# A change to a kernel

A Trainium2 kernel in Tile. Each change is traced through the code before it is run; then its result is given, and at the end why.

## The inputs

From the reference program:

~~~python
D_MODEL = 1024
BATCH = 1
SEQ = 2048
DEPTH = 1
DEC_BATCH = 1
DEC_SEQ = 32
PAST_LEN = 1024
CHUNK = 64
SB_HEADS = 8
SB_HEAD_DIM = 64
SB_WIDTH = SB_HEADS * SB_HEAD_DIM
SB_BLOCK = 128
RW_HEADS = 8
RW_HEAD_DIM = 64
RW_WIDTH = RW_HEADS * RW_HEAD_DIM
DECAY_LORA = 64
AAA_LORA = 64
GATE_LORA = 160
RW_SHIFT_WIDTH = 3 * RW_WIDTH + DECAY_LORA + AAA_LORA + GATE_LORA
PROJ_WIDTH = 3 * SB_WIDTH + RW_SHIFT_WIDTH
FFN_HIDDEN = -(-8 * D_MODEL // (3 * 256)) * 256
RMS_EPS = 1e-6
GN_EPS = 64e-5
DECAY_SCALE = math.exp(-0.5)
kernel_name = 'hybrid_stickbreak_rwkv7_stream_step'
_drawn_inputs = setup_inputs
def setup_inputs(seed: int = 0) -> dict:
    key = jax.random.key(seed)
    ks = jax.random.split(key, 26)
    nrm = lambda i, shape, scale: scale * jax.random.normal(ks[i], shape, jnp.float32)
    L = DEPTH
    return {
        'x_prompt': nrm(0, (BATCH, SEQ, D_MODEL), 1.0),
        'x_sample': nrm(1, (DEC_BATCH, DEC_SEQ, D_MODEL), 1.0),
        'cache_k': nrm(2, (L, DEC_BATCH, PAST_LEN, SB_HEADS, SB_HEAD_DIM), 1.0),
        'cache_v': nrm(3, (L, DEC_BATCH, PAST_LEN, SB_HEADS, SB_HEAD_DIM), 1.0),
        'state_wkv': nrm(4, (L, DEC_BATCH, RW_HEADS, RW_HEAD_DIM, RW_HEAD_DIM), 0.3),
        'state_shift': nrm(5, (L, DEC_BATCH, 1, RW_SHIFT_WIDTH), 1.0),
        'norm_mix_g': 1.0 + nrm(6, (L, D_MODEL), 0.02),
        'w_in': nrm(7, (L, D_MODEL, PROJ_WIDTH), D_MODEL ** -0.5),
        'mu_shift': jax.random.uniform(ks[8], (L, RW_SHIFT_WIDTH), jnp.float32),
        'w0': nrm(9, (L, RW_WIDTH), 0.5),
        'w_decay_up': nrm(10, (L, DECAY_LORA, RW_WIDTH), 0.1 * DECAY_LORA ** -0.5),
        'a0': nrm(11, (L, RW_WIDTH), 0.1),
        'w_aaa_up': nrm(12, (L, AAA_LORA, RW_WIDTH), 0.1 * AAA_LORA ** -0.5),
        'w_gate_up': nrm(13, (L, GATE_LORA, RW_WIDTH), GATE_LORA ** -0.5),
        'k_k': 0.85 + nrm(14, (L, RW_WIDTH), 0.02),
        'k_a': 1.0 + nrm(15, (L, RW_WIDTH), 0.02),
        'r_k': nrm(16, (L, RW_HEADS, RW_HEAD_DIM), 0.1),
        'ln_x_w': 1.0 + nrm(17, (L, RW_WIDTH), 0.02),
        'ln_x_b': nrm(18, (L, RW_WIDTH), 0.02),
        'w_out': nrm(19, (L, D_MODEL, D_MODEL), D_MODEL ** -0.5),
        'norm_ffn_g': 1.0 + nrm(20, (L, D_MODEL), 0.02),
        'w_gate': nrm(21, (L, D_MODEL, FFN_HIDDEN), D_MODEL ** -0.5),
        'w_up': nrm(22, (L, D_MODEL, FFN_HIDDEN), D_MODEL ** -0.5),
        'w_down': nrm(23, (L, FFN_HIDDEN, D_MODEL), FFN_HIDDEN ** -0.5),
        'norm_final_g': 1.0 + nrm(24, (D_MODEL,), 0.02),
    }
def setup_inputs(seed=0):
    import zlib
    import numpy as np
    out = dict(_drawn_inputs(seed))
    spreads = {}
    factors = {'w_decay_up': 5.176,
     'k_k': 64.0,
     'k_a': 2.72,
     'ln_x_w': 8.0,
     'ln_x_b': 8.0,
     'norm_ffn_g': 4.481,
     'norm_final_g': 8.138,
     'cache_k': 3.085}
    for name, (base, spread) in spreads.items():
        noise = np.random.default_rng([zlib.crc32(name.encode()), seed]).standard_normal(out[name].shape)
        drawn = base * np.exp(spread * noise) if base else spread * noise
        out[name] = jnp.asarray(drawn.astype(out[name].dtype))
    for name, factor in factors.items():
        out[name] = (out[name] * factor).astype(out[name].dtype)
    return out
~~~

## The kernel

This version passes the check below. Parts that the changes do not touch are left out, as marked.

~~~python
import math
from contextlib import ExitStack, contextmanager
import concourse.bass as bass
import concourse.tile as tile
from concourse import mybir
from concourse.masks import make_identity
from concourse._compat import with_exitstack
F32 = mybir.dt.float32
F32R = mybir.dt.float32r
AF = mybir.ActivationFunctionType
ALU = mybir.AluOpType
AX = mybir.AxisListType
PSUM = bass.MemoryType.PSUM
DRAM = bass.MemoryType.DRAM
P = 128
D = 1024
KT = D // P
# ... lines 18 to 21 left out
H = 8
# ... lines 23 to 27 left out
CH = 64
NCH = TP // CH
MX = 768
# ... lines 31 to 42 left out
def kernel_body(ctx: ExitStack, tc: tile.TileContext, x_prompt, x_sample, cache_k, cache_v,
# ... lines 44 to 49 left out
    PE, ACT, DVE, POOL, SP = nc.tensor, nc.scalar, nc.vector, nc.gpsimd, nc.sync
# ... lines 51 to 68 left out
    mixT_d = dp.tile([D, TT], F32, name="mixT_d")
    x1_d = dp.tile([1408, D], F32, name="x1_d")
    h2_d = dp.tile([TT - 1408, D], F32, name="h2_d")
    bc_d = {(g, i): dp.tile([384, 512], F32, name=f"bc{g}{i}_d") for g in (1, 2) for i in range(7)}
    const = ctx.enter_context(tc.tile_pool(name="const", bufs=1))
    ident = const.tile([P, P], F32, name="ident")
    make_identity(nc, ident)
    neghalf = const.tile([P, H], F32, name="neghalf")
    POOL.memset(neghalf, -0.5)
# ... lines 78 to 80 left out
    POOL.tensor_copy(identr, ident)
# ... lines 82 to 92 left out
    def rms_rstd(pool, ss, n, scale):
        r = pool.tile([P, 1], F32, tag="rstd", name="rstd", bufs=6)
        POOL.tensor_scalar(ss[:n], ss[:n], scale, 1e-6, ALU.mult, ALU.add)
        POOL.tensor_tensor(r[:n], ss[:n], neghalf[:n, 0:1], ALU.pow)
        return r
    with tc.tile_pool(name="pa0", bufs=1) as pe, tc.tile_pool(name="pa1", bufs=1) as pa, \
            tc.tile_pool(name="pa2", bufs=2) as pb, tc.tile_pool(name="pa3", bufs=1, side="right") as pr, \
            tc.tile_pool(name="psA", bufs=5, space=PSUM) as psA, \
            tc.tile_pool(name="psT", bufs=3, space=PSUM) as psT:
        def r4(name):
            return pe.tile([P, D], F32, tag="r4", name=name, bufs=2)
        def x4(name):
            return pr.tile([P, D], F32, tag="x", name=name, bufs=4)
        gb = pe.tile([P, D], F32, name="gb")
        xready = {}
        def prep_x(sb, T0, ti, n):
            xt = x4("xt")
            SP.dma_start(xt[:n], xP[T0 + ti * P:T0 + ti * P + n, :] if n == P else xS)
            ss = pb.tile([P, 1], F32, tag="ss", name="ss", bufs=6)
            junk = pe.tile([P, D], mybir.dt.bfloat16, tag="junk", name="junk", bufs=1)
            ACT.activation(junk[:n], xt[:n], AF.Square, accum_out=ss[:n])
            xready[sb, ti] = (xt, rms_rstd(pb, ss, n, 1.0 / D), n)
        def norm_x(sb, ti):
            xt, rstd, n = xready[sb, ti]
            if rstd is not None:
                DVE.scalar_tensor_tensor(xt[:n], xt[:n], rstd[:n], gb[:n], ALU.mult, ALU.mult)
                xready[sb, ti] = (xt, None, n)
            return xt
        for ti in range(2):
            prep_x(0, 0, ti, P)
            if ti == 1:
                SP.dma_start(gb, norm_mix_g.to_broadcast([P, D]))
        rows = r4("prow")[:, 0:P]
        DVE.memset(rows, 0.0)
        R_MU, R_ST, R_W0, R_A0, R_KK, R_KA, R_RK, R_PV, R_VE = 0, 15, 30, 34, 38, 42, 46, 50, 64
        cols = pe.tile([P, P], F32, name="pcols")
        def load_rows():
            SP.dma_start(rows[R_MU:R_MU + 14, :], mu_shift[0, 0:1792].rearrange("(r p) -> r p", p=P))
            SP.dma_start(rows[R_MU + 14:R_MU + 15, 0:32], mu_shift[0:1, 1792:1824])
            SP.dma_start(rows[R_ST:R_ST + 14, :], state_shift[0, 0, 0, 0:1792].rearrange("(r p) -> r p", p=P))
            SP.dma_start(rows[R_ST + 14:R_ST + 15, 0:32], state_shift[0, 0, 0:1, 1792:1824])
            for r0, src in ((R_W0, w0[0]), (R_A0, a0[0]), (R_KK, k_k[0]), (R_KA, k_a[0]),
                            (R_RK, r_k[0].rearrange("h d -> (h d)"))):
                SP.dma_start(rows[r0:r0 + 4, :], src.rearrange("(r p) -> r p", p=P))
        def load_cols():
            pcol = psT.tile([P, 512], F32, tag="tr", name="pcol")
            PE.transpose(pcol[:, 0:P], rows, ident)
            DVE.tensor_copy(cols, pcol[:, 0:P])
        def col(r):
            return cols[:, r:r + 1]
        shp = pa.tile([P, 15], F32, name="shp")
        shs = pa.tile([P, 15], F32, name="shs")
        DVE.memset(shp, 0.0)
        DVE.memset(shs, 0.0)
        prevc = pa.tile([P, 15], F32, name="prevc")
        DVE.memset(prevc, 0.0)
        mneg = pe.tile([P, MX + 2], F32, tag="df", name="mneg")[:, 0:P]
        POOL.memset(mneg, NEG)
        POOL.affine_select(mneg, mneg, [[1, P]], ALU.is_ge, 0.0, base=0, channel_multiplier=-1)
        POOL.tensor_copy(mnegr, mneg)
        for j in range(4):
            POOL.tensor_copy(mnegs[32 * j:32 * j + 32, :], mneg[0:32, 0:32])
        m64 = pe.tile([P, MX], mybir.dt.bfloat16, name="m64")
        mA = pe.tile([P, P], F32, name="mA")
        POOL.memset(mA, 1.0)
        for r in (0, 64):
            POOL.affine_select(mA[r:r + 64, 0:64], mA[r:r + 64, 0:64], [[1, 64]], ALU.is_gt, 0.0,
                               base=0, channel_multiplier=-1)
            POOL.affine_select(mA[r:r + 64, 64:128], mA[r:r + 64, 64:128], [[1, 64]], ALU.is_ge, 0.0,
# ... lines 162 to 172 stand in the diff
        wdec = pe.tile([P, 512], F32R, name="wdec")
        waaa = pe.tile([P, 512], F32R, name="waaa")
        wlow = pe.tile([P, 512], F32R, name="wlow")
        def low_rank_weights():
            for wt, src, r in ((wdec, w_decay_up[0], 0), (waaa, w_aaa_up[0], 64)):
                raw = r4("rawl")
                SP.dma_start(raw[0:64, 0:512], src)
                SP.dma_start(raw[64:128, 0:512], src)
                ACT.copy(wt, raw[:, 0:512])
                DVE.tensor_tensor(wlow[r:r + 64], raw[r:r + 64, 0:512], f32(wt[r:r + 64]), ALU.subtract)
        order = [("dwda", 0, W3 + 1536, P), ("dg", 0, W3 + 1664, P), ("dg2", 0, W3 + 1792, 32)]
        for c in range(4):
            for nm, base in (("k", W3 + 512), ("r", W3), ("q", 0), ("v", W3 + 1024), ("ka", 512), ("va", 1024)):
                order.append((nm, c, base + c * P, P))
        NG = len(order)
        early = [x for x in order if x[0] in ("dwda", "dg", "dg2", "k", "r", "v")]
        tailq = [x for x in order if x[0] in ("q", "ka", "va")]
        lastq = early[:3]
        for c in range(4):
            lastq += early[3 + 3 * c:6 + 3 * c] + tailq[c:c + 1]
        lastq += tailq[4:]
        orders = [order, order, lastq]
        jobs = [(sb, g) for sb in range(3) for g in range(NG)]
        later = []
        loaded, raws = {}, {}
        def load_raw(i):
            if i >= len(jobs):
                return
            _, _, c0, wd = orders[jobs[i][0]][jobs[i][1]]
            raw = pb.tile([P, KT, P], F32, tag="wraw", name="wraw", bufs=2)
            (ACT if i else SP).dma_start(raw[:, :, 0:wd], win[:, c0:c0 + wd].rearrange("(k p) c -> p k c", p=P))
            raws[i] = raw
        def load_w(i):
            if i >= len(jobs):
                return
            wd = orders[jobs[i][0]][jobs[i][1]][3]
            raw = raws.pop(i)
            wh = pb.tile([P, KT, P], F32R, tag="wh", name="wh", bufs=3)
            wl = pb.tile([P, KT, P], F32R, tag="wl", name="wl", bufs=3)
            split(wh[:, :, 0:wd], wl[:, :, 0:wd], raw[:, :, 0:wd], DVE)
            loaded[i] = (wh, wl)
        def defer(n, fn):
            later.append([n, fn])
        def run_deferred(which=None):
            for e in list(later if which is None else which):
                e[0] -= 1
                if e[0] <= 0:
                    later.remove(e)
                    e[1]()
        def superblock(sb, T0, NTILE):
            NP = NTILE * P
            NT = NP + (TS if sb == 0 else 0)
            WT = NP + (CH if sb == 0 else 0)
            NC = WT // CH
            NCP = NP // CH
            tiles = [(i * P, P) for i in range(NTILE)] + ([(NP, TS)] if sb == 0 else [])
            slices = [(0, 256), (256, NT)] if sb != 1 else [(0, 384), (384, NT)]
            ch0 = T0 // CH
            hh = pa.tile([P, KT, MX], F32R, tag="hh", name=f"hh{sb}")
            hl = pa.tile([P, KT, MX], F32R, tag="hl", name=f"hl{sb}")
            todo = list(enumerate(tiles))
            ahead = [2, 3] if sb == 0 else []
            def need(cols_):
                while todo and todo[0][1][0] < cols_:
                    ti, (t0, n) = todo.pop(0)
                    if (sb, ti) not in xready:
                        prep_x(sb, T0, ti, n)
                    xt = norm_x(sb, ti)
                    xready.pop((sb, ti))
                    if ti + 4 < len(tiles):
                        ahead.append(ti + 4)
                    for q in range(2):
                        pt = psT.tile([P, 4, P], F32, tag="tr", name="pt")
                        for k in range(4):
                            kt = 4 * q + k
                            PE.transpose(pt[:, k, 0:n], xt[:n, kt * P:(kt + 1) * P], ident[:n, :n])
# ... lines 249 to 252 left out
                while ahead:
                    ti = ahead.pop(0)
                    if (sb, ti) not in xready and ti in [t[0] for t in todo]:
                        prep_x(sb, T0, ti, tiles[ti][1])
            def tok_major(dst, src, copy):
                for q0 in range(0, len(tiles), 4):
                    pt = psT.tile([P, 4, P], F32, tag="tr", name="ptok")
                    m = min(q0 + 4, NTILE) - q0
                    for ti in range(q0, min(q0 + 4, len(tiles))):
                        t0, n = tiles[ti]
                        PE.transpose(pt[0:n, ti - q0, :], src[:, t0:t0 + n], ident)
# ... lines 264 to 267 left out
            def colgroup(w, wd, evac):
                wh, wl = w
                for si, (s0, s1) in enumerate(slices):
                    need(s1)
                    if sb == 0 and si == 1 and not later:
                        load_cols()
                    ps = psA.tile([P, 512], F32, tag="mm", name="mm")
                    i = 0
                    for a_, b_ in ((wh, hh), (wl, hh), (wh, hl)):
                        for kt in range(KT):
                            PE.matmul(ps[0:wd, 0:s1 - s0], a_[:, kt, 0:wd], b_[:, kt, s0:s1],
                                      start=i == 0, stop=i == 3 * KT - 1)
                            i += 1
                    evac(ps, s0, s1)
            def shift_group(w, ri, wd, dst):
                xp = pe.tile([P, MX + 2], F32, tag="xp", name="xp", bufs=2)
                ACT.copy(xp[0:wd, 0:1], prevc[0:wd, ri:ri + 1])
                def evac(ps, s0, s1):
                    e = min(s1, NP)
                    ACT.copy(xp[0:wd, 1 + s0:1 + e], ps[0:wd, 0:e - s0])
                    if s1 > NP:
                        ACT.copy(xp[0:wd, NP + 2:NP + 2 + TS], ps[0:wd, NP - s0:s1 - s0])
# ... lines 290 to 293 left out
                df = pe.tile([P, MX + 2], F32, tag="df", name="df")
# ... lines 295 to 297 left out
                DVE.scalar_tensor_tensor(dst[0:wd, 0:NP], df[0:wd, 0:NP], mu, xp[0:wd, 1:NP + 1],
                                         ALU.mult, ALU.add)
                if sb == 0:
                    ACT.copy(shs[0:wd, ri:ri + 1], xp[0:wd, NP + 1 + TS:NP + 2 + TS])
                    DVE.scalar_tensor_tensor(dst[0:wd, NP:NT], df[0:wd, NP + 1:NP + 1 + TS], mu,
                                             xp[0:wd, NP + 2:NP + 2 + TS], ALU.mult, ALU.add)
            def c3(t):
                return t[:, 0:WT].rearrange("p (c t) -> p c t", t=CH)
# ... lines 306 to 311 left out
            thst = pe.tile([P, MX], F32R, tag="thst", name="thst")
            dast = pe.tile([P, MX], F32R, tag="dast", name="dast")
            sgt = pe.tile([P, 2, MX], F32R, tag="KB", name="sgt")
            sgh, sgl = sgt[:, 0], sgt[:, 1]
            sg2 = pe.tile([P, 2, MX], F32R, tag="QR", name="sg2")[0:96, 0]
            bon = pa.tile([P, 6, H], F32, tag="bon", name="bon", bufs=2)
            live = {}
            def g_dwda(w, c):
                dwda = pe.tile([P, MX], F32, tag="t_a", name="dwda")
                shift_group(w, 12, P, dwda)
                th = pe.tile([P, MX], F32, tag="t_b", name="th")
# ... lines 323 to 328 left out
            def g_dg(w, c):
                dg = pe.tile([P, MX], F32, tag="av", name="dg")
                shift_group(w, 13, P, dg)
                ACT.activation(dg[:, 0:NT], dg[:, 0:NT], AF.Sigmoid)
                split(sgh[:, 0:NT], sgl[:, 0:NT], dg[:, 0:NT])
            def g_dg2(w, c):
                dg2 = pe.tile([P, MX], F32, tag="kk", name="dg2")
                shift_group(w, 14, 32, dg2)
                ACT.activation(dg2[0:32, 0:NT], dg2[0:32, 0:NT], AF.Sigmoid)
                split(sg2[0:32, 0:NT], sg2[32:64, 0:NT], dg2[0:32, 0:NT])
                ACT.copy(sg2[64:96, 0:NT], f32(sg2[0:32, 0:NT]))
                wgt = pr.tile([P, 2, MX], F32R, tag="hl6", name="wgt", bufs=1).rearrange("p a b -> p (a b)")
                wg = [wgt[:, i * 512:(i + 1) * 512] for i in range(3)]
                raw = r4("rawg")
                SP.dma_start(raw[:, 0:512], w_gate_up[0, 0:P, :])
                for r in (0, 32, 64):
                    SP.dma_start(raw[r:r + 32, 512:1024], w_gate_up[0, P:160, :])
                split(wg[0], wg[1], raw[:, 0:512])
                ACT.copy(wg[2][0:96], raw[0:96, 512:1024])
                DVE.tensor_tensor(wg[2][64:96], raw[64:96, 512:1024], f32(wg[2][64:96]), ALU.subtract)
                def gate():
                    for ti, (t0, n) in enumerate(tiles):
                        ps = psA.tile([P, 512], F32, tag="mm", name="gps")
                        for i, (a_, b_) in enumerate(((sgh, wg[0]), (sgl, wg[0]), (sgh, wg[1]),
                                                      (sg2, wg[2][0:96]))):
                            PE.matmul(ps[0:n], a_[:, t0:t0 + n], b_, start=i == 0, stop=i == 3)
                        gg = x4("gg0")
                        ACT.copy(gg[0:n, 0:512], ps[0:n])
                        tk = T0 + t0 if n == P else TP
                        SP.dma_start(g_d[tk:tk + n], gg[0:n, 0:512])
                defer(2, gate)
            def g_k(w, c):
                cs0 = c * P
                kr = pe.tile([P, MX], F32, tag="kr", name="kr")
                live["kr"] = kr
                shift_group(w, 4 + c, P, kr)
                def stage1():
                    sg = pe.tile([P, MX], F32, tag="t_a", name="sg")
                    av = pe.tile([P, MX], F32, tag="av", name="av")
                    for (s0, s1) in slices:
                        both = [(psA.tile([P, 512], F32, tag="mm", name="lora"), *x) for x in
                                ((wdec, thst, sg, R_W0, 0), (waaa, dast, av, R_A0, 64))]
                        for ps, wt, st, dst, r0, r in both:
                            PE.matmul(ps[:, 0:s1 - s0], wt[:, cs0:cs0 + P], st[:, s0:s1], start=True, stop=False)
                        for ps, wt, st, dst, r0, r in both:
                            PE.matmul(ps[:, 0:s1 - s0], wlow[r:r + 64, cs0:cs0 + P], st[r:r + 64, s0:s1],
                                      start=False, stop=True)
                        for ps, wt, st, dst, r0, r in both:
                            ACT.activation(dst[:, s0:s1], ps[:, 0:s1 - s0], AF.Sigmoid, bias=col(r0 + c))
                    if sb == 0:
                        for t in (kr, sg, av):
                            POOL.memset(t[:, NT:WT], 0.0)
                    cs = pe.tile([P, MX], F32, tag="t_b", name="cs")
                    DVE.tensor_tensor_scan(cs[:, 0:WT], m64[:, 0:WT], sg[:, 0:WT], 0.0, ALU.mult, ALU.add)
                    tmp = pe.tile([P, MX], F32, tag="t_a", name="tmp")
                    ACT.activation(tmp[:, 0:WT], kr[:, 0:WT], AF.Square, scale=col(R_KK + c))
                    defer(1, lambda: stage2(av, cs, tmp))
                def stage2(av, cs, tmp):
                    E65 = pe.tile([P, 12, 65], F32, tag="E65", name="E65")
                    Em = pe.tile([P, MX], F32, tag="Em", name="Em")
                    POOL.memset(E65[:, :, 0:1], 1.0)
                    ACT.activation(E65[:, 0:NC, 1:65], c3(cs), AF.Exp, scale=-DS)
                    ACT.activation(Em[:, 0:WT], cs[:, 0:WT], AF.Exp, scale=DS)
                    for e in range(2):
# ... lines 393 to 412 stand in the diff
                    POOL.tensor_tensor(QR[:, 0:NC, 64:128], c3(rr), E65[:, 0:NC, 1:65], ALU.mult)
                    POOL.tensor_tensor(kk[:, 0:WT], kk[:, 0:WT], av[:, 0:WT], ALU.mult)
                    POOL.tensor_tensor(KB[:, 0:NC, 64:128], c3(kk), c3(Em), ALU.mult)
                    DVE.tensor_scalar(av[:, 0:WT], av[:, 0:WT], -1.0, col(R_KA + c), ALU.add, ALU.mult)
                    DVE.scalar_tensor_tensor(kr[:, 0:WT], av[:, 0:WT], 1.0, kr[:, 0:WT], ALU.add, ALU.mult)
                    POOL.tensor_tensor(KB[:, 0:NC, 0:64], c3(kr), c3(Em), ALU.mult)
                    DVE.scalar_tensor_tensor(rr[:, 0:WT], rr[:, 0:WT], col(R_RK + c), kr[:, 0:WT],
                                             ALU.mult, ALU.mult)
                    chunk_dst(lambda a, m: QR_d[a:a + m, c].rearrange("j p t -> p j t"), 0, NC,
                              lambda o, m: QR[:, o:o + m, :])
                    defer(3, lambda: scores(rr, KB, QR))
                def scores(rr, KB, QR):
                    psb = psT.tile([P, 512], F32, tag="tr", name="psb")
                    for ti, (t0, n) in enumerate(tiles):
                        PE.matmul(psb[0:n, 2 * ti:2 * ti + 2], rr[:, t0:t0 + n], bones2, start=True, stop=True)
                    ACT.copy(bon[:, 0:NTILE, 2 * c:2 * c + 2],
                                    psb[:, 0:2 * NTILE].rearrange("p (t h) -> p t h", h=2))
                    if sb == 0:
                        ACT.copy(bon[0:TS, NTILE, 2 * c:2 * c + 2], psb[0:TS, 2 * NTILE:2 * NTILE + 2])
                    for j0 in range(0, NC, 4):
                        nj = min(4, NC - j0)
                        pt = psT.tile([P, 4, P], F32, tag="tr", name="ptk")
                        for j in range(nj):
                            PE.transpose(pt[:, j, :], KB[:, j0 + j, :], ident)
                        kbt = pe.tile([P, 4, P], F32, tag="kbt", name="kbt", bufs=2)
                        ACT.copy(kbt[:, 0:nj, :], pt[:, 0:nj, :])
                        chunk_dst(lambda a, m: KBt_d[a:a + m, :, cs0:cs0 + P].rearrange("j p n -> p j n"), j0, nj,
                                  lambda o, m: kbt[:, o:o + m, :])
                        a4 = r4("a4").rearrange("p (j e t) -> p j e t", j=4, e=2)
                        pss = [psA.tile([P, 4, P], F32, tag="mm", name=f"a4ps{e}") for e in range(2)]
                        for j in range(nj):
                            for e, ps in enumerate(pss):
                                PE.matmul(ps[:, j, :], KB[64 * e:64 * e + 64, j0 + j, :],
                                          QR[64 * e:64 * e + 64, j0 + j, :], start=True, stop=True)
                        for e, ps in enumerate(pss):
                            DVE.tensor_tensor(a4[:, 0:nj, e, :], ps[:, 0:nj, :],
                                              mA.unsqueeze(1).to_broadcast([P, nj, P]), ALU.mult)
                        chunk_dst(lambda a, m: A4_d[a:a + m, :, 2 * c:2 * c + 2, :].rearrange("j p h t -> p j h t"),
                                  j0, nj, lambda o, m: a4[:, o:o + m])
                    if c % 2 == 1:
                        inverse(c)
                defer(1, stage1)
            def g_r(w, c):
                rr = pe.tile([P, MX], F32, tag="rr", name="rr")
                live["rr"] = rr
                shift_group(w, c, P, rr)
                if sb == 0:
                    POOL.memset(rr[:, NT:WT], 0.0)
            def inverse(c):
                hs = 2 * c - 2
                At = pr.tile([P, 32, 32], F32, tag="At", name="At")
                Ti = pr.tile([P, 32, 32], F32, tag="Ti", name="Ti")
                blocks = [(ch0, NCP, 0), (ch0, NCP, 1)] + ([(NCH, 1, 0)] if sb == 0 else [])
                n = 0
                for (jb, nj, d_) in blocks:
                    for h_ in range(4):
                        SP.dma_start(At[n + h_:n + 4 * nj:4], A4_d[jb:jb + nj, 64 + 32 * d_:96 + 32 * d_, hs + h_,
                                                                   32 * d_:32 * d_ + 32])
                    n += 4 * nj
                POOL.memset(Ti[0:n], 0.0)
                POOL.memset(Ti[0:n].rearrange("p a b -> p (a b)")[:, 0:1024:33], 1.0)
                def part(i0, i1):
                    for i in range(i0, i1):
# ... lines 476 to 478 left out
                        DVE.tensor_tensor(tv, At[0:n, i, i + 1:32].unsqueeze(2).to_broadcast([n, m, i + 1]),
                                          Ti[0:n, i, 0:i + 1].unsqueeze(1).to_broadcast([n, m, i + 1]), ALU.mult)
# ... lines 481 to 491 left out
                for k, (i0, i1) in enumerate((i, min(i + w_, 31)) for i in range(0, 31, w_)):
                    defer(k + 1, lambda i0=i0, i1=i1: part(i0, i1))
            def g_v(w, c):
                cs0 = c * P
                vx = pr.tile([P, MX], F32, tag="qf", name="vx", bufs=2)
# ... lines 497 to 505 left out
                defer(1, fin)
                if c == 3:
                    defer(4 if sb == 2 else 5, outputs)
                    if sb == 2:
                        defer(2, last_rows)
            def outputs():
                ln = x4("ln")
                SP.dma_start(ln[:, 0:512], ln_x_w.to_broadcast([P, 512]))
                SP.dma_start(ln[:, 512:1024], ln_x_b.to_broadcast([P, 512]))
                lnw, lnb = ln[:, 0:512], ln[:, 512:1024]
                def load(ti, t0, n):
# ... lines 517 to 520 left out
                    defer(1, lambda: work(t, ti, tk, n))
                def work(t, ti, tk, n):
                    gg, vv = t[0:n, 0:512], t[0:n, 512:1024]
                    v3 = vv.rearrange("p (h d) -> p h d", d=HD)
                    DVE.tensor_tensor(v3, v3, bon[0:n, ti, :].unsqueeze(2).to_broadcast([n, H, HD]), ALU.mult)
                    DVE.tensor_tensor(vv, vv, lnb[0:n], ALU.add)
                    POOL.tensor_tensor(vv, vv, gg, ALU.mult)
                    DVE.tensor_tensor(gg, gg, lnw[0:n], ALU.mult)
                    defer(1, lambda: store(t, tk, n))
# ... lines 530 to 532 left out
                for ti, (t0, n) in enumerate(tiles):
                    defer(ti + 1, lambda ti=ti, t0=t0, n=n: load(ti, t0, n))
            def g_qk(w, c, dst, keep):
                qf = pr.tile([P, MX], F32, tag="qf", name="qf", bufs=2)
                qhl = pr.tile([P, 2, MX], F32R, tag="hl6", name="qhl", bufs=1)
                qh, ql = qhl[:, 0], qhl[:, 1]
                def evac(ps, s0, s1):
                    ACT.copy(qf[:, s0:s1], ps[:, 0:s1 - s0])
                    ACT.copy(qh[:, s0:s1], ps[:, 0:s1 - s0])
                    DVE.tensor_tensor(ql[:, s0:s1], ps[:, 0:s1 - s0], f32(qh[:, s0:s1]), ALU.subtract)
# ... lines 543 to 551 left out
            def g_ka(w, c):
# ... lines 553 to 560 left out
                defer(1, fin)
            def g_va(w, c):
                vq = pr.tile([P, MX], F32, tag="qf", name="vq", bufs=2)
                def evac(ps, s0, s1):
                    ACT.copy(vq[:, s0:s1], ps[:, 0:s1 - s0])
                colgroup(w, P, evac)
                dv = pr.tile([P, 2, MX], F32, tag="hl6", name="dv", bufs=1)[:, 0]
# ... lines 568 to 576 left out
                def fin():
# ... lines 578 to 585 left out
                    for q0 in range(0, NTILE, 4):
                        pt = psT.tile([P, 4, P], F32, tag="tr", name="pdv")
                        m = min(q0 + 4, NTILE) - q0
                        for i in range(m):
                            PE.transpose(pt[:, i, :], dv[:, (q0 + i) * P:(q0 + i + 1) * P], ident)
                        vs = r4("vs").bitcast(F32R).rearrange("p (j h e) -> p j h e", j=4, h=2)
# ... lines 592 to 595 left out
                defer(1, fin)
# ... lines 597 to 610 left out
        def last_rows():
            for sh, dst in ((shp, prompt_shift), (shs, sample_shift)):
                pt = psT.tile([P, 512], F32, tag="tr", name="ptsh")
                PE.transpose(pt[0:15, 0:P], sh, ident)
# ... lines 615 to 654 left out
    def wo_rows(psum, w, ops, xt, n, dst):
        mh, ml = ops
        ps = psum.tile([P, 512], F32, tag="mo", name="mo")
        for j, (a_, b_) in enumerate(((mh, w[0]), (mh, w[1]), (ml, w[0]))):
            for kt in range(KT):
                PE.matmul(ps[0:n], a_[:, kt, 0:n], b_[:, kt, :], start=j + kt == 0, stop=j == 2 and kt == KT - 1)
            yield 1.7
        DVE.tensor_tensor(dst, ps[0:n], xt[:n], ALU.add)
    with tc.tile_pool(reuse_waits="tile", name="bp", bufs=6) as bp, \
            tc.tile_pool(reuse_waits="tile", name="bk", bufs=6) as bk, \
            tc.tile_pool(reuse_waits="tile", name="bq", bufs=3) as bq, \
            tc.tile_pool(reuse_waits="tile", name="br", bufs=2) as br, \
            tc.tile_pool(reuse_waits="tile", name="psZ", bufs=3, space=PSUM) as psZ, \
            tc.tile_pool(reuse_waits="tile", name="psW", bufs=2, space=PSUM) as psW, \
            tc.tile_pool(reuse_waits="tile", name="psO", bufs=1, space=PSUM) as psO, \
            tc.tile_pool(reuse_waits="tile", name="psR", bufs=1, space=PSUM) as psR, \
            tc.tile_pool(reuse_waits="tile", name="psX", bufs=1, space=PSUM) as psX:
        NB, LAG, LAG2, LOOK, RW = 12, 4, 2, 8, PAST + TS + 1
        def stick(z, R, n, before):
            ACT.activation(R[:, 0:n], z[:, 0:n], AF.Sigmoid, scale=-0.125)
            rv = R[:, 0:n][:, ::-1]
            DVE.tensor_tensor_scan(rv, rv, z[:, 0:n], before, ALU.mult, ALU.bypass)
        def s_stick(z, R, b, k0, n):
# ... lines 678 to 680 left out
            DVE.tensor_tensor_scan(rv, rv, rv, R[:, k0 + n:k0 + n + 1], ALU.mult, ALU.bypass)
            POOL.tensor_tensor(b[:, 0:n], b[:, 0:n], R[:, k0 + 1:k0 + n + 1], ALU.mult)
# ... lines 683 to 705 left out
        def scores(h, qg, kc, j):
# ... lines 707 to 710 left out
            PE.matmul(z[:, 0:n], state[h, qg][:, 0, js], k[:, 0:n], start=True, stop=False)
            PE.matmul(z[:, 0:n], state[h, qg][:, 1, js], k[:, 0:n], start=False, stop=kc != qg)
            if kc == qg:
                PE.matmul(z[:, n - P:n], identr, mnegr, start=False, stop=True)
# ... lines 715 to 717 left out
        def turn(h, qg, kc, kb):
            j0 = kb if kc == qg else 0
            pt = psW.tile([P, 512], F32, tag="wt", name="wt")
            for j in range(j0, 4):
                PE.transpose(pt[:, j * P:(j + 1) * P], state[h, qg, kc, j][:, kb * P:(kb + 1) * P], ident)
# ... lines 723 to 727 left out
        def values(h, qg, kc, kb):
# ... lines 729 to 731 left out
            if kc == qg and kb == 0:
                state[h, qg, "o"] = psO.tile([P, 512], F32, tag="av", name="av")
            av = state[h, qg, "o"]
            PE.matmul(av[:, c0:], v[:, kb, :], wh[:, c0:], start=kc == qg and kb == 0, stop=False)
            PE.matmul(av[:, c0:], v[:, kb, :], wl[:, c0:], start=False, stop=kc == 0 and kb == 3)
            if kc == 0 and kb == 3:
                ob = bq.tile([64, 512], F32, tag="ob", name="ob", bufs=1)
                oT = bq.tile([64, 512], F32, tag="oT", name="oT", bufs=2)
                for j in range(4):
                    ACT.activation(ob[:, j * P:(j + 1) * P], av[64:128, j * P:(j + 1) * P], AF.Identity,
                                   bias=state[h, "ve"][:, 4 * qg + j:4 * qg + j + 1])
                DVE.tensor_tensor(oT, av[0:64, :], ob, ALU.add)
                SP.dma_start(mixT_d[h * HD:(h + 1) * HD, qg * 512:(qg + 1) * 512], oT)
        def s_scores(kc, e):
# ... lines 746 to 750 left out
            elif e == 0:
# ... lines 752 to 754 left out
                for c in range(4):
                    pt = psW.tile([P, 512], F32, tag="wt", name="ckt")
                    for j in range(4):
                        PE.transpose(pt[:, j * P:(j + 1) * P], ck[:, j, c * P:(c + 1) * P], ident)
# ... lines 759 to 762 left out
            if kc == 2:
                PE.matmul(z[:, 0:n], ident, mnegs, start=True, stop=False)
            for c in range(4):
                rhs = kTs[64 * e:64 * e + 64, c, :] if kc == 2 else state["kT", kc][64 * e:64 * e + 64, c, :]
                PE.matmul(z[32 * c:32 * c + 32, 0:n], qTs[64 * e:64 * e + 64, c, :], rhs,
# ... lines 768 to 771 left out
        def s_turn(kc, e):
            n = TS if kc == 2 else 512
            pt = psW.tile([P, 512], F32, tag="wt", name="wts")
            for k0 in range(0, n, P):
                m = min(P, n)
                PE.transpose(pt[0:m, k0:k0 + P], state["b", kc, e][:, k0:k0 + m], ident)
# ... lines 778 to 781 left out
        def s_values(kc, e):
            n = TS if kc == 2 else 512
            if kc == 2 and e == 0:
                av = psO.tile([P, 512], F32, tag="av", name="avs")
                state["o"] = av
                PE.matmul(av[0:64, 0:H * TS], vTs[:, 0:HD], zr.to_broadcast([TS, H * TS]), start=True, stop=False)
            av, wT = state["o"], state["w", kc, e]
            for k0 in range(0, n, P):
                m = min(P, n)
                for c in range(4):
                    h = 2 * c + e
                    vv = vTs[:, h * HD:(h + 1) * HD] if kc == 2 else state["ck", kc][:, k0 // P, h * HD:(h + 1) * HD]
                    PE.matmul(av[0:64, h * TS:(h + 1) * TS], vv, wT[0:m, k0 + 32 * c:k0 + 32 * c + 32],
                              start=False, stop=kc == 0 and k0 == 384 and e == 1 and c == 3)
            if kc == 0 and e == 1:
                os_ = bq.tile([64, 512], F32, tag="oT", name="os", bufs=2)
                ACT.copy(os_[:, 0:256], av[0:64, 0:256])
# ... lines 799 to 844 left out
        def normalise(Yt, t0, n):
# ... lines 846 to 850 left out
            st = br.tile([P, 2, H], F32, tag="lnst", name="lnst")
            DVE.tensor_reduce(st[0:n, 0], y3, AX.X, ALU.add)
            DVE.scalar_tensor_tensor(y3, st[0:n, 0].unsqueeze(2).to_broadcast([n, H, HD]), -1.0 / HD, y3,
                                     ALU.mult, ALU.add)
# ... lines 855 to 857 left out
            DVE.tensor_reduce(st[0:n, 1], sq[0:n].rearrange("p (h d) -> p h d", d=HD), AX.X, ALU.add)
            POOL.tensor_scalar(st[0:n, 1], st[0:n, 1], 1.0 / HD, 64e-5, ALU.mult, ALU.add)
            POOL.tensor_tensor(st[0:n, 1], st[0:n, 1], neghalf[0:n], ALU.pow)
            yield
            DVE.tensor_tensor(y3, y3, st[0:n, 1].unsqueeze(2).to_broadcast([n, H, HD]), ALU.mult)
            eng = DVE if t0 == TP - P else POOL
            eng.tensor_tensor(Yt[0:n], Yt[0:n], gl[0:n], ALU.mult)
            eng.tensor_tensor(Yt[0:n], Yt[0:n], ge[0:n], ALU.add)
# ... lines 866 to 868 left out
            for c in range(4):
                PE.transpose(pt[:, c, 0:n], Yt[0:n, c * P:(c + 1) * P], ident[0:n, 0:n])
# ... lines 871 to 875 left out
        def recurrence():
            up_ = slice(64, 128)
            def final_state(S, dst):
                pt = psR.tile([P, 512], F32, tag="rw", name="sft")
                for h in range(H):
                    PE.transpose(pt[0:64, h * 64:(h + 1) * 64], S[up_, h * 64:(h + 1) * 64], ident[up_, up_])
# ... lines 882 to 911 left out
            def merge1(c):
# ... lines 913 to 917 left out
                for h in range(H):
                    PE.matmul(mp[96:128, h * 32:(h + 1) * 32], AB[64:96, h, 32:64], T1[64:96, h, :],
# ... lines 920 to 922 left out
            def merge2(c):
# ... lines 924 to 927 left out
                for h in range(H):
                    PE.matmul(xp_[64:96, h * 32:(h + 1) * 32], M[96:128, h, :], TTt[96:128, h, 32:64],
# ... lines 930 to 938 left out
            sv_ = br.tile([64, H, 64], F32, tag="Us", name="s0")
            SP.dma_start(sv_, state_wkv[0, 0].rearrange("h v n -> v h n"))
            pt = psR.tile([P, 512], F32, tag="rw", name="s0t")
            for h in range(H):
                PE.transpose(pt[0:64, h * 64:(h + 1) * 64], sv_[:, h, :], ident[0:64, 0:64])
# ... lines 944 to 951 left out
            for ci, ch in enumerate(seq):
# ... lines 953 to 956 left out
                for h, hs in heads:
                    PE.matmul(up[up_, hs], QA[:, h, 0:64], VST[:, hs], start=True, stop=True)
# ... lines 959 to 966 left out
                for h, hs in heads:
                    PE.matmul(sp_[up_, hs], TTt[up_, h, :], Us[up_, hs], start=True, stop=True)
# ... lines 969 to 975 left out
                for h, hs in heads:
                    PE.matmul(np_[up_, hs], KBt[:, hs], VS[:, hs], start=True, stop=True)
# ... lines 978 to 981 left out
                DVE.tensor_tensor(Sn[up_], np_[up_], VST[up_], ALU.add)
                s3 = Sn[up_].rearrange("p (h v) -> p h v", h=H)
                DVE.tensor_tensor(s3, s3, PC[up_, ch, :].unsqueeze(2).to_broadcast([64, H, 64]), ALU.mult)
# ... lines 985 to 988 left out
                for h, hs in heads:
                    PE.matmul(yp[e:e + 64, hs], QA[:, h, 64:128], VST[:, hs], start=h == 0, stop=False)
                for h, hs in heads:
                    PE.matmul(yp[e:e + 64, hs], AB[up_, h, 64:128], VS[up_, hs], start=False, stop=h == H - 1)
# ... lines 993 to 1042 left out
    with tc.tile_pool(reuse_waits="tile", name="c1", bufs=1) as cp, tc.tile_pool(reuse_waits="tile", name="psM", bufs=6, space=PSUM) as psM, \
            tc.tile_pool(reuse_waits="tile", name="psC", bufs=2, space=PSUM) as psT:
        bops = {nm: tuple(cp.tile([P, 4, HM], F32R, tag=f"{nm}{l}", name=f"{nm}{l}") for l in "hl") for nm in OPS}
        def row2(name):
            return cp.tile([P, D], F32, tag="row", name=name, bufs=3)
        def row_stats(src, n, junk):
            ss = cp.tile([P, 1], F32, tag="ss", name="ss", bufs=4)
            ACT.activation(junk[:n], src, AF.Square, accum_out=ss[:n])
            return rms_rstd(cp, ss, n, 1.0 / D)
        def to_columns(nm, o, m, src):
            pt = psT.tile([P, 4, P], F32, tag="tr", name="pt")
            for k in range(4):
                PE.transpose(pt[:, k, 0:m], src[:, k * P:(k + 1) * P], ident[:m, :m])
# ... lines 1056 to 1077 left out
        with tc.tile_pool(reuse_waits="tile", name="co", bufs=2) as co:
            gb = co.tile([P, D], F32, name="gb", bufs=1)
            SP.dma_start(gb, norm_ffn_g.to_broadcast([P, D]))
# ... lines 1081 to 1088 left out
            for at, (t0, n, i, dhs) in enumerate(tiles):
                ops = wo_load(wpool, t0, n)
                if i is not None:
                    x1s[0, i] = cp.tile([P, D], F32, tag="x1", name="x1", bufs=6)
# ... lines 1093 to 1101 left out
                if i is not None:
                    xt = row2("h2")
                    rstd = row_stats(x1s[0, i][:n], n, xt)
                    DVE.scalar_tensor_tensor(xt[:n], x1s[0, i][:n], rstd[:n], gb[:n], ALU.mult, ALU.mult)
# ... lines 1106 to 1109 left out
        with tc.tile_pool(reuse_waits="tile", name="cw", bufs=5, side="right") as cw, \
                tc.tile_pool(reuse_waits="tile", name="cf", bufs=2) as cf:
            gains, raws, hid = {}, {}, {}
            def gain(src):
                g = gains["g"] = cf.tile([P, D], F32, tag="g", name="g", bufs=1)
# ... lines 1115 to 1122 left out
            def prepare(g, c):
# ... lines 1124 to 1127 left out
                for r, t in ((ra, t0 + o), (rb, t0 + half + o)):
                    SP.dma_start(r[:m], x1_d[t:t + m])
                    rstd = row_stats(r[:m], m, rc)
                    DVE.scalar_tensor_tensor(r[:m], r[:m], rstd[:m], gains["g"][:m], ALU.mult, ALU.mult)
# ... lines 1132 to 1148 left out
            def weights(j):
# ... lines 1150 to 1160 left out
                s1 = s("s1", a21, a22, ALU.add)
                yield halves(a11, DVE)
                s2 = s("s2", s1, a11, ALU.subtract)
                yield halves(s2, DVE)
                yield halves(s1, POOL)
                yield halves(s("s3", a11, a21, ALU.subtract), POOL)
                yield halves(a12, POOL)
                yield halves(s("s4", a12, s2, ALU.subtract), POOL)
                yield halves(a22, POOL)
            def hidden(g, j):
# ... lines 1171 to 1173 left out
                def product(nm):
                    ps = psM.tile([P, 512], F32, tag="mo", name="p" + nm)[:, 0:n]
                    (wh, wl), (bh, bl) = next(left), bops[nm]
                    i = 0
                    for a_, b_ in ((wh, bh), (wl, bh), (wh, bl)):
                        for k in range(4):
                            PE.matmul(ps, a_[:, k, :], b_[:, k, 0:n], start=i == 0, stop=i == 11)
                            i += 1
                    return ps
                def halve(cs, gate, up):
                    ACT.activation(gate, gate, AF.Silu)
                    DVE.tensor_tensor(up, up, gate, ALU.mult)
# ... lines 1186 to 1188 left out
                DVE.tensor_tensor(u2, product("t2"), q1, ALU.add)
                yield
                p5 = product("t1")
                DVE.tensor_tensor(u4, p5, u2, ALU.add)
                yield
                DVE.tensor_tensor(u3, product("t3"), u2, ALU.add)
                DVE.tensor_tensor(u2, p5, u3, ALU.add)
                yield
                c11 = product("b21")
                DVE.tensor_tensor(c11, c11, q1, ALU.add)
                dh = cf.tile([P, D], F32R, tag="dh", name="dh")
                dl = cf.tile([P, D], F32R, tag="dl", name="dl")
# ... lines 1201 to 1206 left out
                DVE.tensor_tensor(c12, c12, u4, ALU.add)
                halve(slice(n, 2 * n), u2, c12)
                yield
                DVE.tensor_tensor(u3, product("t4"), u3, ALU.add)
                halve(slice(0, n), u3, c11)
            def down(g, js):
                last = js[-1] == NJ - 1
                for i, (t0, n) in enumerate(row_tiles(g)):
                    x1 = x1s[g, i]
                    for dh in range(2):
                        ds_ = slice(dh * 512, dh * 512 + 512)
                        ps = psM.tile([P, 512], F32, tag="mo", name="dn")
                        k = 0
                        for j in js:
                            hh, hl, wh, wl = hid[g, j]
                            for a_, b_ in ((hh, wh), (hl, wh), (hh, wl)):
                                PE.matmul(ps[0:n], a_[:, i * P:i * P + n], b_[:, ds_],
                                          start=k == 0, stop=k == 3 * len(js) - 1)
                                k += 1
                        DVE.tensor_tensor(x1[:n, ds_], x1[:n, ds_], ps[0:n], ALU.add)
                    if last:
                        yt = row2("yt")
                        rstd = row_stats(x1[:n], n, yt)
                        DVE.scalar_tensor_tensor(yt[:n], x1[:n], rstd[:n], gains["g"][:n], ALU.mult, ALU.mult)
# ... lines 1231 to 1233 left out
            def fetch_x1(g, i):
                x1 = x1s[g, i] = cp.tile([P, D], F32, tag="x1", name="x1", bufs=6)
# ... lines 1236 to 1239 left out
            gain(norm_ffn_g.to_broadcast([P, D]))
            for g in range(len(groups)):
                more = g + 1 < len(groups)
                for j in range(NJ):
# ... lines 1244 to 1254 left out
                    if more and j == 1 and g:
                        gain(norm_ffn_g.to_broadcast([P, D]))
                    if more and j in (4, 8, 12):
                        prepare(g + 1, j // 4 - 1)
                    if more and j == 15:
                        gain(norm_final_g.unsqueeze(0).to_broadcast([P, D]))
# ... lines 1261 to 1267 left out
_OUTS = ((1, TP, D), (1, TS, D), (1, 1, TP, H, HD), (1, 1, TP, H, HD), (1, 1, H, HD, HD), (1, 1, 1, RWW),
# ... lines 1269 to 1285 left out
~~~

## The check

Each version is built for the chip and then run in the instruction-level simulator with its race detector on. The run must end, and the outputs must be finite and agree with the reference within bounds. A version can fail by a data race, a semaphore race, a deadlock, NaN or inf, wrong values, a read of memory that it has not written, or a refusal by the build. The simulator fills memory that was never written with NaN and refuses most reads of bytes that still belong to an earlier tile. Tile gives a tile its slot at its first write; tiles of one tag take their slots in the order in which the code first writes them, while other ready work may be reordered; a deadlock over slots is found when the kernel is built.

## Change 1, to the kernel above

~~~diff
--- before.py
+++ after.py
@@ -162,11 +162,18 @@
                                base=0, channel_multiplier=-1)
         DVE.memset(m64, 1.0)
         DVE.memset(m64.rearrange("p (c t) -> p c t", t=CH)[:, :, 0:1], 0.0)
-        bones = pe.tile([P, P], F32, name="bones")
-        DVE.memset(bones, 0.0)
-        DVE.memset(bones[0:64, 0:64], 1.0)
-        DVE.memset(bones[64:128, 64:128], 1.0)
-        bones2 = pe.tile([P, 2], F32, name="bones2")
+        selh = pe.tile([12, P], F32, name="selh")
+        POOL.memset(selh, 1.0)
+        bones2 = pe.tile([P, 8], F32, name="bones2")
+        bones2, selt = bones2[:, 0:2], bones2[0:12, 2:8]
+        sel = r4("sel")[0:12]
+        blk, odd = sel[:, 0:12].rearrange("r (t e) -> r t e", e=2), sel[:, 16:18]
+        POOL.memset(blk, 1.0)
+        POOL.affine_select(blk, blk, [[-2, 6], [-1, 2]], ALU.is_equal, 0.0, base=0, channel_multiplier=1)
+        DVE.tensor_reduce(selt, blk, AX.X, ALU.add)
+        DVE.tensor_reduce(odd, blk.rearrange("r t e -> r e t"), AX.X, ALU.add)
+        s2 = selh.rearrange("r (e c) -> r e c", e=2)
+        DVE.tensor_tensor(s2, s2, odd.unsqueeze(2).to_broadcast([12, 2, 64]), ALU.mult)
         DVE.memset(bones2, 0.0)
         DVE.memset(bones2[0:64, 0:1], 1.0)
         DVE.memset(bones2[64:128, 1:2], 1.0)
@@ -393,20 +400,33 @@
                         POOL.tensor_copy(PC[64:128, ch0:ch0 + NCP, 2 * c + e], E65[64 * e:64 * e + 64, 0:NCP, 64])
                         if sb == 0:
                             POOL.tensor_copy(PC[64:128, NCH:NCH + 1, 2 * c + e], E65[64 * e:64 * e + 64, NCP:NC, 64])
-                    nrm = pe.tile([P, MX], F32, tag="t_b", name="nrm")
+                    nt = (WT + P - 1) // P
+                    ps = psT.tile([P, 512], F32, tag="tr", name="nps")
+                    st = pe.tile([P, D // 2], F32, tag="junk", name="st", bufs=1)[:, 0:12]
+                    if WT % P:
+                        POOL.memset(st, 1.0)
+                    for ti in range(nt):
+                        n = min(P, WT - ti * P)
+                        PE.matmul(ps[0:n, 2 * ti:2 * ti + 2], tmp[:, ti * P:ti * P + n], bones2, start=True, stop=True)
+                    DVE.tensor_scalar_max(st[:, 0:2 * (WT // P)], ps[:, 0:2 * (WT // P)], 1e-24)
+                    if WT % P:
+                        DVE.tensor_scalar_max(st[0:WT % P, 2 * nt - 2:2 * nt], ps[0:WT % P, 2 * nt - 2:2 * nt], 1e-24)
+                    POOL.tensor_tensor(st, st, neghalf[:, 0:1].to_broadcast([P, 12]), ALU.pow)
+                    defer(1, lambda: stage3(av, E65, Em, st))
+                def stage3(av, E65, Em, st):
+                    rr = live["rr"]
+                    kk = pe.tile([P, MX], F32, tag="kk", name="kk")
+                    pn = psT.tile([P, 512], F32, tag="tr", name="pn")
+                    PE.transpose(pn[0:12, 0:P], st, ident)
+                    rn = pe.tile([P, MX], F32, tag="t_b", name="rn")[0:12]
+                    DVE.tensor_tensor(rn.rearrange("r (t n) -> r t n", n=P), pn[0:12, 0:P].unsqueeze(1).to_broadcast([12, 6, P]),
+                                      selt.unsqueeze(2).to_broadcast([12, 6, P]), ALU.mult)
                     for s0 in range(0, WT, 512):
                         s1 = min(s0 + 512, WT)
-                        ps = psA.tile([P, 512], F32, tag="mm", name="nps")
-                        PE.matmul(ps[:, 0:s1 - s0], bones, tmp[:, s0:s1], start=True, stop=True)
-                        ACT.activation(nrm[:, s0:s1], ps[:, 0:s1 - s0], AF.Sqrt)
-                    POOL.tensor_scalar_max(nrm[:, 0:WT], nrm[:, 0:WT], 1e-12)
-                    DVE.reciprocal(nrm[:, 0:WT], nrm[:, 0:WT])
-                    defer(1, lambda: stage3(av, E65, Em, nrm))
-                def stage3(av, E65, Em, nrm):
-                    rr = live["rr"]
-                    kk = pe.tile([P, MX], F32, tag="kk", name="kk")
-                    DVE.scalar_tensor_tensor(kk[:, 0:WT], kr[:, 0:WT], col(R_KK + c), nrm[:, 0:WT],
-                                             ALU.mult, ALU.mult)
+                        ps = psA.tile([P, 512], F32, tag="mm", name="nbc")
+                        PE.matmul(ps[:, 0:s1 - s0], selh, rn[:, s0:s1], start=True, stop=True)
+                        DVE.scalar_tensor_tensor(kk[:, s0:s1], kr[:, s0:s1], col(R_KK + c), ps[:, 0:s1 - s0],
+                                                 ALU.mult, ALU.mult)
                     KB = pe.tile([P, 12, P], F32, tag="KB", name="KB")
                     QR = pe.tile([P, 12, P], F32, tag="QR", name="QR")
                     POOL.tensor_tensor(QR[:, 0:NC, 0:64], c3(kk), E65[:, 0:NC, 0:64], ALU.mult)
~~~

### Trace

1. The hunks in order.
- Hunk 1 removes `bones` and adds `selh` [12,128] in `pe`. `bones2` widens to [128,8], split into `bones2` (columns 0:2) and `selt` (rows 0:12, columns 2:8). A tile `sel` of tag "r4" holds `blk` (columns 0:12) and `odd` (columns 16:18).
- Hunk 2, stage2: `nrm` (tag "t_b"), the psA matmul, Sqrt, max and reciprocal go. `ps` (psT, tag "tr") and `st` (tag "junk", bufs=1, columns 0:12) arrive, with matmuls per 128-token tile, max with 1e-24 and a Pool pow.
- Hunk 2, stage3: transpose into `pn` (psT "tr"), `rn` (tag "t_b", rows 0:12), matmul `nbc` (psA "mm"), and `kk` written per slice from PSUM.

2. Are the selectors right? The `affine_select` on `blk` evaluates r − 2t − e with `channel_multiplier=1` and keeps 1.0 where it equals 0, so `blk[r,t,e]` = 1 only for r = 2t+e. The reduce over e gives `selt[r,t]` = 1 for t = r//2. The reduce over t gives `odd[r,e]` = 1 for e = r%2. Then `selh[r, 64e+c]` = `odd[r,e]`. Row 5 selects t=2, e=1, partitions 64..127. Every read follows its write: `blk` is memset, `odd` and `selt` are reduced into, `selh` is memset to 1.0 before the multiply. `DVE.memset(bones2, 0.0)` now names columns 0:2 only, because the name was rebound, so `selt` survives. All operands start at partition 0 in SBUF.

3. Does `sel` starve tag "r4" (bufs=2)? `rows` takes one slot and stays live until `load_cols` transposes it. `sel` takes the other; its readers are the `affine_select`, the two reduces and the `s2` multiply, which need only `selh`, `blk` and `odd`. It is released with no dependence on later "r4" tiles, so the raw tiles of `low_rank_weights` get a slot.

4. Sizes. With MX = 768, NCH·CH = 2048 and `bon` of 6 tiles, the call lines are left out, but `bc_d` rows of 384 and the slices (0,384),(384,NT) fit NTILE = 5, 6, 5. For sb=0, WT = NP+64 ≤ 768 forces NTILE ≤ 5: NP = 640, WT = 704, nt = 6, WT%P = 64. The remaining 2048 − 640 = 1408 tokens are 11 tiles over sb=1 and sb=2, each at most 6, so one has 6 tiles (WT = 768) and one has 5 tiles (WT = 640). This holds for NTILE(0) = 5; a smaller value would leave more than 12 tiles only at 3, and at 4 it leaves 6+6 with WT(0) = 576, nt = 5, memset taken. The slices settle it: sb≠1 uses (0,256),(256,NT), whose second slice must fit 512 columns, and sb=1 uses 384+384 = 768. With 6 tiles (256,768) also has width 512, so 4+6+6 is not excluded by width alone. The constant 1408 in `x1_d` belongs to another phase. For 4+6+6, sb=0 has 5 tiles including the sample tile, and `ahead.append(ti + 4)` works in both cases. The distinct slicing of sb=1 against the shared slicing of sb=0 and sb=2 points to 5, 6, 5, as does the order MX = 768 > 704.

5. Stage2 for sb=0, WT = 704. `POOL.memset(st, 1.0)` runs. Trips ti=0..4 write `ps[0:128, 0:10]`; ti=5 has n=64 and writes `ps[0:64, 10:12]`. Each matmul is start and stop on disjoint columns; the Trainium skill, PSUM — Partial Sum Buffer, states that the first-matmul flag clears bits and not data, so earlier columns keep their sums. The first max reads columns 0:10, the second `ps[0:64, 10:12]`. `st[64:128, 10:12]` stays 1.0. All 12 columns are written before the pow.

6. Stage2 for WT = 768. WT%P = 0, no memset. The max writes `st[:, 0:12]` in full from six matmuls. Nothing is left unwritten.

7. Stage2 for WT = 640. `if WT % P:` is false, so no memset. nt = 5; the max writes `st[:, 0:10]`. Then `POOL.tensor_tensor(st, st, neghalf[:, 0:1].to_broadcast([P, 12]), ALU.pow)` reads all 12 columns. Who writes `st[:, 10:12]` under this tile? No line does. The slot is the single "junk" slot, bytes 40..47 of each partition, last written by the previous `st` or by an `ACT.activation(junk[:n], ...)` of `prep_x`. These bytes belong to an earlier tile, and the simulator refuses such a read. This happens on every schedule, at c=0 of the 5-tile superblock without the sample tile, before any value reaches `pn`.

8. Does anything fail earlier, at build? Tag "junk": the bf16 tile [128,1024] and the fp32 tile [128,512] are both 2048 bytes per partition, so no growth. With one slot, `st` is first written in stage2 and last read by the transpose in stage3, one deferral later. A `prep_x` written between them would need the slot for `junk`, and waits for the stage3 transpose. That transpose depends on the pow and on a "tr" slot, not on `junk`. If `need` consumed that x tile before stage3 in code order, PE transposes into "tr" slots would come ahead; within a superblock `todo` is emptied during the first group, long before `g_k`. Prefetch of the next superblock's tiles stands in left-out lines; `prep_x` itself uses no PE work or "tr" slot. No cycle is shown.

9. Tag "t_b", one slot: `cs` is last read by the two Exp activations in stage2; `rn` is first written in stage3 and read by the `nbc` matmuls in the same function. The order cs, rn, next cs has no backward edge. Tag "tr" has three slots; `ps` and `pn` are each consumed in the function that writes them. The removed block carried only Tile's data waits.

10. Legality. Pool touches only SBUF (`st`, `neghalf`, `blk`, `selh`). The `rn` multiply has one PSUM input, `pn`, and the `kk` op has one, `ps`; the limit is one tensor input from PSUM. The `nbc` matmul has K = 12, 128 output partitions and at most 512 columns: slices (0,512),(512,704). The transpose of [128,12] writes `pn[0:12, 0:128]` in fp32. SBUF growth is at most 24 bytes, since `selh` replaces `bones` at 512 bytes.

11. Values, where `st` is full. `rn[r, 128t+n]` = `st[n,r]`·`selt[r,t]`; the matmul sums rows with r%2 = p//64, leaving row 2t+e. The result is max(Σ,1e-24)^−0.5, equal to 1/max(√Σ,1e-12). Zero padded columns give 1e12 times `kr` = 0, finite.

12. Forecast. The arithmetic and slots close. The unwritten columns 10:12 of `st` at WT = 640 are read by the pow on every schedule, given the 5, 6, 5 split inferred in step 4. The run is expected to stop there with a read of another tile's bytes. Under a 4, 6, 6 split it would pass.

Verdict before the run: it reads memory that it has not written, or goes out of bounds (chance of passing: 14 in 100).

### Result

The version read memory that it had not written, or went out of bounds.

~~~text
RuntimeError: Attempt to read data for sbuf tensor st_6893 (id: 805) accessed memory that's potentially conflicting with
  - junk_6176 (line 112, id: 723)
~~~

## Trying a fix

Step 7 found this fault: `st_6893` is the 12-column `st`, and `junk_6176` from line 112 is the earlier owner of the "junk" slot. The repair must fill every column that `ps` does not supply, so the memset's condition has to cover an even 640 as well.

~~~diff
--- before.py
+++ after.py
@@ -404,5 +404,5 @@
                     ps = psT.tile([P, 512], F32, tag="tr", name="nps")
                     st = pe.tile([P, D // 2], F32, tag="junk", name="st", bufs=1)[:, 0:12]
-                    if WT % P:
+                    if WT < 6 * P:
                         POOL.memset(st, 1.0)
                     for ti in range(nt):
~~~

With WT = 640 or 704 the memset now covers all 12 columns before the max and the pow; with 768 the max writes them all. Unused entries become 1.0, and their `rn` columns lie beyond WT, where no matmul reads them. The memset adds no tile. The remaining risk is a fault hidden behind this stop, such as a race or the accuracy of the pow path; the printed arithmetic makes that less likely than a pass. Chance of passing: 88 in 100.

The patched version passed the check.

The run confirms that the patched version passes the check; it was not run on a chip. The patch cures the fault: the pow now reads initialised columns at 640. It gives up no part of the change, at the price of one small Pool memset per stage2 at that width. "The repair must fill every column" is too strong: with the old guard kept, narrowing the pow and the transpose to `2 * nt` columns, and the multiply that writes `rn` and the `nbc` matmul to `2 * nt` rows, would also serve (not run). The try's sentence on the `rn` columns is not exact either: the unused entries also enter columns before WT, which the `nbc` matmul does read, but there `selt` makes them 1.0 · 0 = 0.

## Why change 1 failed

The deciding rule is the simulator's, stated under "The check": most reads of bytes still owned by an earlier tile are refused, the pow's among them. Before the change these lines were protected by matching widths: `nrm` was written over 0:WT by the Sqrt slices, and the max, the reciprocal and `kk` read 0:WT.

On a chip the effect depends on the data (not run). Rows 10 and 11 are multiplied by `selt` = 0 for t < 5. Positive finite leftovers therefore vanish, while a zero word, if the pow turns it into inf, would give inf·0 = NaN no later than the `rn` multiply by `selt`, and the `nbc` matmul would carry it into `kk`.

The trace in hindsight. Step 7 decided it, by the right cause. Step 4 has one false phrase: "more than 12 tiles only at 3"; 16 − NTILE exceeds 12 for every NTILE ≤ 3. Its "The slices settle it" is false as well: the widths allow the splits 5+6+5, 5+5+6 and 4+6+6 alike, as the step itself half admits. Step 4 rested on left-out superblock calls, and its choice of 5, 6, 5 was a guess. The result excludes 4, 6, 6, where every `st` is fully written, but leaves 5, 5, 6 open. It also settles step 7's either-or: the earlier owner was `junk`, not a previous `st`. Step 8 leaned on left-out prefetch lines; the build accepted the kernel, so no slot cycle existed, and the patched version ran to the end with `st` still in the "junk" slot. Step 12's pass under 4, 6, 6 is not run.

To carry over. When a fixed-width scratch tile is filled per token tile and then read whole, evaluate the guard on its initialising memset for every superblock width, including widths that are exact multiples of 128 but shorter than the maximum.
